# A change to a kernel

A Trainium2 kernel in Tile. Each change is traced through the code before it is run; then its result is given, and at the end why.

## The reference

~~~python
import math
import jax, jax.numpy as jnp
from jax import lax
import numpy as np
D_MODEL = 1024
BATCH = 1
SEQ = 512
DEPTH = 2
HEAD_DIM = 64
MIX_WIDTH = D_MODEL
FOURIER_WIDTH = MIX_WIDTH // 2
N_HEADS = (MIX_WIDTH - FOURIER_WIDTH) // HEAD_DIM
N_KV_HEADS = 2
KV_GROUP = N_HEADS // N_KV_HEADS
WINDOW = 128
BLOCK = 128
ROPE_THETA = 10000.0
D_FF = 2816
CONV_WIDTH = 3
EPS = 1e-6
Q_COLS = N_HEADS * HEAD_DIM
KV_COLS = N_KV_HEADS * HEAD_DIM
IN_COLS = FOURIER_WIDTH + Q_COLS + 2 * KV_COLS
kernel_name = "hybrid_fourier_swa_convffn_encoder"
def rmsnorm(x, g):
    xf = x.astype(jnp.float32)
    y = xf * lax.rsqrt(jnp.mean(xf * xf, axis=-1, keepdims=True) + EPS)
    return (y * g.astype(jnp.float32)).astype(x.dtype)
def rope(x):
    s, d = x.shape[1], x.shape[-1]
    inv_freq = 1.0 / (ROPE_THETA ** (jnp.arange(0, d, 2, dtype=jnp.float32) / d))
    ang = jnp.arange(s, dtype=jnp.float32)[:, None] * inv_freq[None, :]
    cos = jnp.cos(ang)[None, :, None, :]
    sin = jnp.sin(ang)[None, :, None, :]
    xf = x.astype(jnp.float32)
    x1, x2 = xf[..., : d // 2], xf[..., d // 2:]
    return jnp.concatenate([x1 * cos - x2 * sin, x2 * cos + x1 * sin], axis=-1).astype(x.dtype)
def fourier_mix(u, w_f, b_f):
    f = jnp.fft.fft2(u.astype(jnp.float32), axes=(1, 2), norm="ortho").real.astype(u.dtype)
    return f @ w_f + b_f
def windowed_gqa(q, k, v, sink):
    b, s, _, d = q.shape
    nb = s // BLOCK
    qb = q.reshape(b, nb, BLOCK, N_KV_HEADS, KV_GROUP, d)
    pad = ((0, 0), (BLOCK, BLOCK), (0, 0), (0, 0))
    kp, vp = jnp.pad(k, pad), jnp.pad(v, pad)
    kb = jnp.concatenate([kp[:, i * BLOCK: i * BLOCK + s].reshape(b, nb, BLOCK, N_KV_HEADS, d) for i in range(3)], axis=2)
    vb = jnp.concatenate([vp[:, i * BLOCK: i * BLOCK + s].reshape(b, nb, BLOCK, N_KV_HEADS, d) for i in range(3)], axis=2)
    scores = jnp.einsum("bnqkgd,bnjkd->bnkgqj", qb, kb).astype(jnp.float32) / math.sqrt(d)
    blk = jnp.arange(nb)[:, None]
    qpos = blk * BLOCK + jnp.arange(BLOCK)[None, :]
    kpos = blk * BLOCK - BLOCK + jnp.arange(3 * BLOCK)[None, :]
    valid = (kpos[:, None, :] >= 0) & (kpos[:, None, :] < s) & (jnp.abs(qpos[:, :, None] - kpos[:, None, :]) <= WINDOW)
    scores = jnp.where(valid[None, :, None, None], scores, jnp.finfo(jnp.float32).min)
    sink_col = jnp.broadcast_to(sink.astype(jnp.float32).reshape(1, 1, N_KV_HEADS, KV_GROUP, 1, 1), scores.shape[:-1] + (1,))
    probs = jax.nn.softmax(jnp.concatenate([scores, sink_col], axis=-1), axis=-1)[..., :-1]
    out = jnp.einsum("bnkgqj,bnjkd->bnqkgd", probs.astype(v.dtype), vb)
    return out.reshape(b, s, N_HEADS * d)
def dwconv_centred(h, w, bias):
    hp = jnp.pad(h, ((0, 0), (1, 1), (0, 0)))
    return hp[:, :-2] * w[0] + hp[:, 1:-1] * w[1] + hp[:, 2:] * w[2] + bias
def setup_inputs(seed: int = 0) -> dict:
    key = jax.random.key(seed)
    ks = jax.random.split(key, 16)
    f32 = jnp.float32
    res_scale = (2.0 * DEPTH) ** -0.5
    def nrm(k, shape, scale):
        return jax.random.normal(k, shape, f32) * scale
    return {
        "x": nrm(ks[0], (BATCH, SEQ, D_MODEL), 1.0),
        "norm1": 1.0 + nrm(ks[1], (DEPTH, D_MODEL), 0.02),
        "w_in": nrm(ks[2], (DEPTH, D_MODEL, IN_COLS), D_MODEL ** -0.5),
        "w_fourier": nrm(ks[3], (DEPTH, FOURIER_WIDTH, FOURIER_WIDTH), FOURIER_WIDTH ** -0.5),
        "b_fourier": nrm(ks[4], (DEPTH, FOURIER_WIDTH), 0.02),
        "q_norm": 1.0 + nrm(ks[5], (DEPTH, HEAD_DIM), 0.02),
        "k_norm": 1.0 + nrm(ks[6], (DEPTH, HEAD_DIM), 0.02),
        "sink": nrm(ks[7], (DEPTH, N_HEADS), 0.5),
        "g_fourier_out": 1.0 + nrm(ks[8], (DEPTH, FOURIER_WIDTH), 0.02),
        "g_attn_out": 1.0 + nrm(ks[9], (DEPTH, Q_COLS), 0.02),
        "w_o": nrm(ks[10], (DEPTH, MIX_WIDTH, D_MODEL), MIX_WIDTH ** -0.5 * res_scale),
        "norm2": 1.0 + nrm(ks[11], (DEPTH, D_MODEL), 0.02),
        "w_up": nrm(ks[12], (DEPTH, D_MODEL, 2 * D_FF), D_MODEL ** -0.5),
        "conv_w": nrm(ks[13], (DEPTH, CONV_WIDTH, 2 * D_FF), CONV_WIDTH ** -0.5),
        "conv_b": nrm(ks[14], (DEPTH, 2 * D_FF), 0.02),
        "w_down": nrm(ks[15], (DEPTH, D_FF, D_MODEL), D_FF ** -0.5 * res_scale),
    }
def reference(x, norm1, w_in, w_fourier, b_fourier, q_norm, k_norm, sink, g_fourier_out, g_attn_out, w_o, norm2, w_up, conv_w, conv_b, w_down):
    b, s, _ = x.shape
    for l in range(DEPTH):
        h = rmsnorm(x, norm1[l])
        p = h @ w_in[l]
        u = p[..., :FOURIER_WIDTH]
        q = p[..., FOURIER_WIDTH:FOURIER_WIDTH + Q_COLS].reshape(b, s, N_HEADS, HEAD_DIM)
        k = p[..., FOURIER_WIDTH + Q_COLS:FOURIER_WIDTH + Q_COLS + KV_COLS].reshape(b, s, N_KV_HEADS, HEAD_DIM)
        v = p[..., FOURIER_WIDTH + Q_COLS + KV_COLS:].reshape(b, s, N_KV_HEADS, HEAD_DIM)
        y_f = fourier_mix(u, w_fourier[l], b_fourier[l])
        q = rope(rmsnorm(q, q_norm[l]))
        k = rope(rmsnorm(k, k_norm[l]))
        y_a = windowed_gqa(q, k, v, sink[l])
        mix = jnp.concatenate([rmsnorm(y_f, g_fourier_out[l]), rmsnorm(y_a, g_attn_out[l])], axis=-1)
        x = x + mix @ w_o[l]
        h = rmsnorm(x, norm2[l])
        up = dwconv_centred(h @ w_up[l], conv_w[l], conv_b[l])
        gate, val = up[..., :D_FF], up[..., D_FF:]
        x = x + (jax.nn.silu(gate) * val) @ w_down[l]
    return x
_drawn_inputs = setup_inputs
def setup_inputs(seed=0):
    import zlib
    import numpy as np
    out = dict(_drawn_inputs(seed))
    spreads = {}
    factors = {'norm1': 3.169,
     'b_fourier': 3.3,
     'q_norm': 6.724,
     'k_norm': 7.362,
     'sink': 8.0,
     'g_fourier_out': 6.714,
     'g_attn_out': 5.834,
     'norm2': 5.515,
     'conv_b': 5.217}
    for name, (base, spread) in spreads.items():
        noise = np.random.default_rng([zlib.crc32(name.encode()), seed]).standard_normal(out[name].shape)
        drawn = base * np.exp(spread * noise) if base else spread * noise
        out[name] = __import__('jax').numpy.asarray(drawn.astype(out[name].dtype))
    for name, factor in factors.items():
        out[name] = (out[name] * factor).astype(out[name].dtype)
    return out
~~~

## The kernel

This version passes the check below.

~~~python
import math
from contextlib import nullcontext
import concourse.bass as bass
import concourse.tile as tile
from concourse import mybir
from concourse.masks import make_identity
F32 = mybir.dt.float32
F32R = mybir.dt.float32r
I32 = mybir.dt.int32
AF = mybir.ActivationFunctionType
ALU = mybir.AluOpType
AX = mybir.AxisListType
PSUM = bass.MemoryType.PSUM
P = 128
D = 1024
S = 512
L = 2
HD = 64
NH = 8
NKV = 2
KT = D // P
NB = S // P
FW = 512
NF = FW // P
DFF = 2816
FT = DFF // P
EPS = 1e-6
NEG = -1.0e30
NWARM = 10
RATE, STEP0 = 1, 12
FFN_BANKS = ("mm", "mm", "mm", "av", "sc", "sc")
GROUPS = [(0, 8), (8, 8), (16, 6)]
def encoder_kernel(tc, t):
    nc = tc.nc
    ctxs = []
    def pool(**kw):
        cm = tc.tile_pool(**kw)
        ctxs.append(cm)
        return cm.__enter__()
    cp = pool(name="const", bufs=1)
    wp = pool(name="weights", bufs=3)
    tp = pool(name="temps", bufs=2)
    sp = pool(name="small", bufs=2)
    ps = pool(name="psum", bufs=2, space=PSUM)
    dp = pool(name="scratch", bufs=1, space=bass.MemoryType.DRAM)
    uid = [0]
    nps = [0]
    def nm(s):
        uid[0] += 1
        return f"{s}_{uid[0]}"
    def f(x):
        return x.bitcast(F32)
    BANKS = {"mm": 3, "sc": 2, "tp": 2, "av": 1}
    TEMPS = {"act": (1024, 8), "m4": (1024, 5), "slab": (1024, 4), "pT": (2560, 2),
             "tA": (512, 6), "tF": (512, 6), "sq": (512, 2), "praw": (1024, 1)}
    def psum(tag="mm"):
        return ps.tile([P, 512], F32, tag=tag, name=nm("ps"), bufs=BANKS[tag])
    def temp(n, tag, dt=F32):
        size, bufs = TEMPS[tag]
        return tp.tile([P, size], dt, tag=tag, name=nm(tag), bufs=bufs)[:, :n]
    def pair(tag, n=512):
        return temp(2 * n, tag, F32R).rearrange("p (s q) -> p s q", s=2)
    def halves(z):
        return [z[:, s, :] for s in range(2)]
    def act(out, in_, func=AF.Copy, **kw):
        return nc.scalar.activation(out, in_, func, **kw)
    def tt(out, a, b, op, eng=None):
        return (eng or nc.vector).tensor_tensor(out, a, b, op=op)
    def stt(out, a, s, b, op0, op1):
        return nc.vector.scalar_tensor_tensor(out=out, in0=a, scalar=s, in1=b, op0=op0, op1=op1)
    def split(hi, lo, src, scale=None, eng=None):
        if scale is None:
            act(hi, src)
            tt(lo, src, f(hi), ALU.subtract, eng)
        else:
            act(hi, src, scale=scale)
            stt(lo, src, scale, f(hi), ALU.mult, ALU.subtract)
    def put(dst, src, scale=None):
        if len(dst) == 2:
            split(dst[0], dst[1], src, scale=scale)
        else:
            act(dst[0], src, scale=1.0 if scale is None else scale)
    def mm3(out, a, b, start, stop, after=None, **kw):
        with tc.issue_after(after) if after is not None else nullcontext():
            if len(a) == 1:
                nc.tensor.matmul(out, a[0], b[0], start=start, stop=stop, **kw)
                return
            nc.tensor.matmul(out, a[0], b[0], start=start, stop=False, **kw)
            nc.tensor.matmul(out, a[1], b[0], start=False, stop=False, **kw)
            nc.tensor.matmul(out, a[0], b[1], start=False, stop=stop, **kw)
    def wtile():
        return wp.tile([P, 1024], F32, tag="wraw", name=nm("wraw"))
    def wload(src, n, raw=None):
        raw = wtile() if raw is None else raw
        nc.sync.dma_start(raw[:, :n], src)
        return raw[:, :n]
    def wsplit(raw, eng=None, hi_eng=None):
        hi = wp.tile([P, 512], F32R, tag="whi", name=nm("whi"), bufs=5)
        lo = wp.tile([P, 512], F32R, tag="wlo", name=nm("wlo"), bufs=5)
        n = raw.shape[-1]
        if hi_eng is None:
            act(hi[:, :n], raw)
        else:
            hi_eng.tensor_copy(hi[:, :n], raw)
        tt(lo[:, :n], raw, f(hi)[:, :n], ALU.subtract, eng)
        return hi, lo
    def wchunks(src, n, step=512, eng=None):
        raw = wload(src, n)
        return [wsplit(raw[:, c:min(c + step, n)], eng) for c in range(0, n, step)]
    kept = {}
    def presplit(l):
        late = []
        def keep(key, src):
            n = src.shape[-1]
            two = [temp(n, "tA", F32R) for _ in range(2)]
            split(two[0], two[1], src)
            kept[key] = [dp.tile([P, n], F32, tag=f"{key}{s}", name=nm("kept")) for s in range(2)]
            store()
            late.append(lambda: [nc.sync.dma_start(o, f(z)) for o, z in zip(kept[key], two)])
        def store():
            while late:
                late.pop()()
        def cols(src, n, step):
            def load():
                raw = temp(1024, "praw")
                nc.sync.dma_start(raw[:, :n], src)
                return [raw[:, c:c + step] for c in range(0, n, step)]
            return load
        def prepare(kind, raw):
            if kind == "u":
                return fold_wu(raw)
            return fold_wf(raw) if kind == "f" else raw
        jobs = []
        for grp in (1, 0):
            for kk in range(KT // 2):
                jobs.append((cols(t["w_qkv"][l, grp, kk], 768, 384), [f"qkv{grp}{2 * kk + i}" for i in range(2)]))
        for kk in range(KT // 2):
            jobs.append((lambda kk=kk: load_wu(l, kk, temp(1024, "praw")), [f"u{2 * kk + i}" for i in range(2)]))
        for j in range(NF):
            jobs.append((lambda j=j: [load_wf(l, j, temp(1024, "praw"))], [f"f{j}"]))
        for half in range(2):
            for mp in range(KT // 2):
                jobs.append((cols(t["w_o"][l, half, :, mp * 1024:(mp + 1) * 1024], 1024, 512),
                             [f"o{half}{2 * mp + i}" for i in range(2)]))
        got = jobs[0][0]()
        for n, (_, keys) in enumerate(jobs):
            for i, key in enumerate(keys):
                keep(key, prepare(key[0], got[i]))
                if i == len(keys) - 1 and n + 1 < len(jobs):
                    got = jobs[n + 1][0]()
                yield
        store()
        while True:
            yield
    def fetch(key, n=512):
        w = [wp.tile([P, 512], F32R, tag=z, name=nm(z), bufs=5) for z in ("whi", "wlo")]
        for o, z in zip(w, kept[key]):
            nc.sync.dma_start(f(o)[:, :n], z)
        return w
    def rsqrt(ssq, n, inv, tag, bufs=2):
        v, r = [sp.tile([P, n], F32, tag=tag + z, name=nm(tag + z), bufs=bufs) for z in "vr"]
        nc.vector.tensor_scalar(v, ssq, inv, EPS, op0=ALU.mult, op1=ALU.add)
        if n <= NB:
            nc.gpsimd.tensor_tensor(r, v, mhalf[:, :1].to_broadcast([P, n]), op=ALU.pow)
            return r
        q = sp.tile([P, n], F32, tag=tag + "q", name=nm(tag + "q"), bufs=bufs)
        it = sp.tile([P, n], I32, tag=tag + "i", name=nm(tag + "i"), bufs=bufs)
        nc.vector.tensor_scalar(it, v.bitcast(I32), 1, None, op0=ALU.logical_shift_right)
        nc.vector.tensor_scalar(r.bitcast(I32), it, -1, float(0x5F3759DF), op0=ALU.mult, op1=ALU.add)
        for _ in range(3):
            tt(q, r, r, ALU.mult)
            stt(q, q, -0.5, v, ALU.mult, ALU.mult)
            stt(r, q, 1.5, r, ALU.add, ALU.mult)
        return r
    def col_rstd(acc, inv, tag="tp"):
        pt = psum(tag)
        for b in range(NB):
            nc.tensor.matmul(pt[:, 2 * b:2 * b + 2], acc[:, b * P:(b + 1) * P], ones2, start=True, stop=True)
        return rsqrt(pt[:, 0:2 * NB:2], NB, inv, "n")
    def row_rstd(r, tag="tp"):
        pt = psum(tag)
        for b in range(NB):
            nc.tensor.matmul(pt[:, b * P:(b + 1) * P], r[:, b:b + 1].to_broadcast([P, P]), ident, start=True, stop=True)
        rb = cp.tile([P, 512], F32, tag="rb", name=nm("rb"), bufs=2)
        act(rb, pt)
        return rb
    pa = cp.tile([P, 72], F32, tag="pa", name="pa")
    nc.sync.dma_start(pa, t["pa"])
    x = [cp.tile([P, 512], F32, tag=f"x{k}", name=f"x{k}") for k in range(KT)]
    first_w = []
    for k in range(KT):
        nc.sync.dma_start(x[k], t["xT"][k])
        if k % 2 == 0 and k < 6:
            first_w.append(wload(t["w_qkv"][0, 1, k // 2], 768))
    pb = cp.tile([P, 1248], F32, tag="pb", name="pb")
    nc.sync.dma_start(pb, t["pb"])
    pos = [0]
    def cut(src, *shape):
        n = math.prod(shape)
        v = src[:, pos[0]:pos[0] + n]
        pos[0] += n
        d = " ".join("abc"[:len(shape)])
        return v.rearrange(f"p ({d}) -> p {d}", **dict(zip("abc", shape)))
    g1, g2 = cut(pa, L, KT), cut(pa, L, KT)
    gF, gA, bF = cut(pa, L, NF), cut(pa, L, NF), cut(pa, L, NF)
    sink = cut(pa, L, NH)
    pos[0] = 0
    cw, cb = cut(pb, L, 3, 2 * FT), cut(pb, L, 2 * FT)
    qkg = cut(pb, L, 4, HD)
    mask = cut(pb, 3 * P)
    zero = temp(512, "sq")
    nc.vector.memset(zero, 0.0)
    warm = temp(512, "sq", F32R)
    act(warm, zero)
    wps = psum("sc")
    for _ in range(NWARM):
        nc.tensor.matmul(wps, warm[:, :P], warm, start=True, stop=True)
    ident = cp.tile([P, P], F32, tag="ident", name="ident")
    make_identity(nc, ident)
    ones2 = cp.tile([P, 2], F32, tag="ones2", name="ones2")
    nc.vector.memset(ones2, 1.0)
    mhalf = cp.tile([P, 1], F32, tag="mhalf", name="mhalf")
    nc.vector.memset(mhalf, -0.5)
    nsink = cp.tile([P, L, NH], F32, tag="nsink", name="nsink")
    nc.vector.tensor_scalar(nsink, sink, -1.0, None, op0=ALU.mult)
    def load_tables(l):
        rows = t["dft"].rearrange("i p c -> (i p) c")[:, 257:]
        tab = []
        for i in range(2):
            raw = temp(512, "m4") if l else cp.tile([P, 512], F32, tag=f"th{i}", name=nm("tab"))
            nc.sync.dma_start(raw[:, :257], t["dft"][i, :, :257])
            if i == 0:
                nc.vector.memset(raw[:1, 257:512], 0.0)
                nc.sync.dma_start(raw[1:16, 257:512], rows[:15])
                nc.sync.dma_start(raw[16:, 257:512], rows[15:P - 1])
            else:
                nc.sync.dma_start(raw[:, 257:512], rows[P - 1:2 * P - 1])
            if l:
                tab.append([cp.tile([P, 512], F32R, tag=f"t{z}{i}", name=nm("tab")) for z in "hl"])
                split(*tab[i], raw)
            else:
                tab.append([raw])
        raw = temp(258, "m4") if l else cp.tile([P, 258], F32, tag="altr", name=nm("altr"))
        nc.vector.memset(raw, 0.0)
        nc.sync.dma_start(raw[:1], t["alt"])
        alt = raw
        if l:
            alt = cp.tile([P, 258], F32R, tag="altr", name=nm("altr"))
            act(alt, raw)
        raw = temp(512, "m4") if l else cp.tile([P, 512], F32, tag="wt0", name=nm("wt"))
        nc.vector.memset(raw, 0.0)
        nc.sync.dma_start(raw[:1], t["w_fourier"][l, 256:257, :])
        wt = [raw]
        if l:
            wt = [cp.tile([P, 512], F32R, tag=f"wt{z}", name=nm("wt")) for z in range(2)]
            split(*wt, raw)
        return tab, alt, wt
    def add_square(acc, src, first, tag="sq"):
        if first:
            act(acc, src, AF.Square)
        else:
            sq = temp(512, tag)
            act(sq, src, AF.Square)
            tt(acc, acc, sq, ALU.add)
    def norm_tile(k, g, acc):
        a = pair("act")
        split(a[:, 0, :], a[:, 1, :], x[k], scale=g[:, k:k + 1])
        add_square(acc, x[k], k == 0)
        return a
    def accum(tag="acc"):
        return cp.tile([P, 512], F32, tag=tag, name=nm(tag), bufs=1)
    def fold(dst, src):
        nc.vector.tensor_copy(dst[..., 0:257:256], src[..., 0:257:256])
        tt(dst[..., 1:256], src[..., 1:256], src[..., 511:256:-1], ALU.add)
        tt(dst[..., 257:512], src[..., 1:256], src[..., 511:256:-1], ALU.subtract)
    def fold_wu(raw, w=None):
        w = temp(512, "tA") if w is None else w
        fold(w, raw)
        return w
    def wwhole():
        return wp.tile([P, 512], F32, tag="whi", name=nm("whi"), bufs=5)
    def load_wf(l, j, raw=None):
        raw = wtile() if raw is None else raw
        nc.sync.dma_start(raw[:, :512].rearrange("p (z c) -> p z c", z=2),
                          t["w_fold"][l, j].rearrange("p (z c) -> p z c", z=2)[:, :, :256])
        return raw
    def fold_wf(raw, w=None):
        w = temp(512, "tA") if w is None else w
        tt(w[:, :256], raw[:, :256], raw[:, 256:512], ALU.add)
        tt(w[:, 256:], raw[:, :256], raw[:, 256:512], ALU.subtract)
        nc.vector.memset(w[:1, 256:384], 0.0)
        return w
    def load_wu(l, kk, raw=None):
        raw = wtile() if raw is None else raw
        nc.sync.dma_start(raw.rearrange("p (k c) -> p k c", k=2),
                          t["w_in"][l, 2 * kk * P:2 * (kk + 1) * P, 0:FW].rearrange("(k p) c -> p k c", p=P))
        return [raw[:, k * 512:(k + 1) * 512] for k in range(2)]
    LANDED = {3: (0, 0), 4: (1, 1), 5: (0, 1), 6: (1, 0)}
    def pieces(kp):
        for tag, n in (("slab", 2), ("pT", 5), ("m4", 2)):
            for _ in range(TEMPS[tag][1]):
                whole = temp(512 * n, tag, F32R)
                yield from [whole[:, i * 512:(i + 1) * 512] for i in range(n)]
    def seven_gu(b1, b2, room):
        t13, t24 = temp(512, "tF"), temp(512, "tF")
        lo, hi = slice(0, 256), slice(256, 512)
        tt(t13[:, lo], b1[:, hi], b1[:, lo], ALU.subtract)
        tt(t13[:, hi], b2[:, hi], b1[:, hi], ALU.subtract)
        tt(t24[:, lo], t13[:, lo], b2[:, hi], ALU.subtract)
        tt(t24[:, hi], t24[:, lo], b2[:, lo], ALU.add)
        g = {}
        one = next(room)
        g["B11"] = [one[:, lo], one[:, hi]]
        split(*g["B11"], b1[:, lo])
        for src, keys in ((b2, ("B21", "B22")), (t13, ("T1", "T3")), (t24, ("T2", "T4"))):
            two = [next(room), next(room)]
            split(*two, src)
            for key, cols in zip(keys, (lo, hi)):
                g[key] = [z[:, cols] for z in two]
        return g
    def seven_w(l, m, f0, kp):
        n = kp * P
        a, b = [wload(t["w_down"][l, m + i, :, f0 * P:f0 * P + 2 * n], 2 * n) for i in range(2)]
        a11, a12, a21, a22 = a[:, :n], a[:, n:], b[:, :n], b[:, n:]
        yield "X", wsplit(a11), "B11", 0, 0
        s1 = temp(n, "tF")
        tt(s1, a21, a22, ALU.add)
        yield "Y", wsplit(s1), "T1", 1, 1
        s2 = temp(n, "tF")
        tt(s2, a11, s1, ALU.subtract)
        yield "X", wsplit(s2), "T2", 0, 1
        yield "Z", wsplit(a12), "B21", 0, 0
        s3 = temp(n, "tF")
        tt(s3, a11, a21, ALU.subtract)
        yield "X", wsplit(s3), "T3", 1, 1
        s4 = temp(n, "tF")
        tt(s4, a12, s2, ALU.add)
        yield "Y", wsplit(s4), "B22", 0, 1
        yield "X", wsplit(a22), "T4", 1, 0
    acc = accum()
    xg = [norm_tile(k, g1[:, 0, :], acc) for k in range(KT)]
    for l in range(L):
        r1 = col_rstd(acc, 1.0 / D)
        vp = cp.tile([P, NB, P], F32, tag="v", name=nm("v"))
        qraw = {}
        for grp in (1, 0):
            pq = [psum("mm" if b < 3 else "av") for b in range(NB)]
            for kk in range(KT // 2):
                if not l:
                    raw = first_w.pop(0) if first_w else wload(t["w_qkv"][l, grp, kk], 768)
                for k in (2 * kk, 2 * kk + 1):
                    if l:
                        w = fetch(f"qkv{grp}{k}", 384)
                    else:
                        w = wsplit(raw[:, (k % 2) * 384:(k % 2 + 1) * 384], hi_eng=nc.vector if grp == 1 else None)
                    for b in range(NB):
                        mm3(pq[b][:, :384], [xg[k][:, s, b * P:(b + 1) * P] for s in range(2)],
                            [w[s][:, :384] for s in range(2)], k == 0, k == KT - 1)
            if grp:
                rb1 = row_rstd(r1)
            z = temp(1536, "pT").rearrange("p (b c) -> p b c", b=NB)
            n = 256 if grp else 384
            for b in range(NB):
                act(z[:, b, :n], pq[b][:, :n], scale=r1[:, b:b + 1])
                if grp:
                    act(vp[:, b, :], pq[b][:, 256:384], scale=r1[:, b:b + 1])
            for i in range(n // P):
                qraw[(3 if i == 0 else "k") if grp else i] = z[:, :, i * P:(i + 1) * P].rearrange("p b (h d) -> p b h d", h=2)
        hs = {}
        def fold_h(k):
            hr = temp(512, "tF")
            stt(hr, x[k], g1[:, l, k:k + 1], rb1, ALU.mult, ALU.mult)
            if l:
                hf = temp(512, "tF")
                fold(hf, hr)
                hs[k] = halves(pair("slab"))
                split(*hs[k], hf)
                return
            if k % 2 == 0:
                two = temp(1024, "slab")
                hs[k], hs[k + 1] = [two[:, :512]], [two[:, 512:]]
            fold(hs[k][0], hr)
        for k in range(4):
            fold_h(k)
        ra = sp.tile([P, 4, NB, HD], F32, tag="ropetab", name=nm("ropetab"), bufs=1)
        nc.sync.dma_start(ra, t["rope"])
        for i in range(4):
            tt(ra[:, i], ra[:, i], qkg[:, l, i, None, :].to_broadcast([P, NB, HD]), ALU.mult)
        ropeA, ropeB = (ra[:, 0], ra[:, 2]), (ra[:, 1], ra[:, 3])
        dims = dict(b=NB, h=2)
        shape = [P, NB, 2, HD]
        qs_scale = {}
        def prep(us):
            n = len(us)
            ssq = sp.tile([P, n, NB, 2], F32, tag=f"qkssq{n}", name=nm("qkssq"), bufs=1)
            t12 = []
            for i, u in enumerate(us):
                two = temp(1024, "act").rearrange("p (z b h d) -> p z b h d", z=2, **dims)
                act(two[:, 1], qraw[u], AF.Square)
                nc.vector.tensor_reduce(out=ssq[:, i], in_=two[:, 1], axis=AX.X, op=ALU.add)
                t12.append(two)
            r = rsqrt(ssq.rearrange("p n b h -> p (n b h)"), n * NB * 2, 1.0 / HD, f"qk{n}", 1)
            r = r.rearrange("p (n b h) -> p n b h", n=n, h=2)
            nr = sp.tile([P, n, NB, 2], F32, tag=f"qknr{n}", name=nm("qknr"), bufs=1)
            nc.vector.tensor_scalar(nr, r, -1.0 / math.sqrt(HD), None, op0=ALU.mult)
            out = []
            for i, u in enumerate(us):
                t1, t2 = t12[i][:, 0], t12[i][:, 1]
                isk = u == "k"
                src = qraw[u]
                if isk:
                    src = t1
                    tt(t1, qraw[u], r[:, i, :, :, None].to_broadcast(shape), ALU.mult)
                else:
                    qs_scale[u] = nr[:, i]
                for z in range(2):
                    d0, d1 = z * 32, 32 - z * 32
                    tt(t2[:, :, :, d0:d0 + 32], src[:, :, :, d1:d1 + 32],
                       ropeB[isk][:, :, None, d0:d0 + 32].to_broadcast([P, NB, 2, 32]), ALU.mult)
                tt(t1, src, ropeA[isk][:, :, None, :].to_broadcast(shape), ALU.mult)
                tt(t1, t1, t2, ALU.add)
                if isk:
                    kss = []
                    for h in range(2):
                        ks = temp(1024, "m4", F32R).rearrange("p (b s c d) -> p b s c d", b=NB, s=2, c=2)
                        split(ks[:, :, 0], ks[:, :, 1], t1[:, :, h, None, :].to_broadcast([P, NB, 2, HD]))
                        kss.append(ks)
                    out.append(kss)
                    continue
                qs = temp(1024, "m4", F32R).rearrange("p (b h s d) -> p b h s d", s=2, **dims)
                split(qs[:, :, :, 0, :], qs[:, :, :, 1, :], t1)
                out.append(qs)
            return out
        def turn_q(qs, tag):
            o = pair(tag)
            for h in range(2):
                pt = psum("tp")
                for b in range(NB):
                    nc.tensor.transpose(pt[:, b * P:(b + 1) * P], f(qs[:, b, h].rearrange("p s d -> p (s d)")), ident)
                act(o[:, h, :], pt)
            return o
        def turn_k(kss):
            o = [pair("m4") for _ in range(NKV)]
            for h in range(2):
                for s in range(2):
                    pt = psum("tp")
                    for b in range(NB):
                        nc.tensor.transpose(pt[:, b * P:(b + 1) * P],
                                            f(kss[h][:, b, s].rearrange("p c d -> p (c d)")), ident)
                    act(o[h][:, s, :], pt)
            return o
        accA = accum()
        steps = []
        ya = {}
        both_ready = mybir.DependencyInfo(mybir.DependencyClass.Sync, mybir.DependencyReason.DATA)
        def attention(p, first_pair):
            g = p // 2
            py = psum("av")
            stats = [[sp.tile([P, NB], F32, tag=f"{z}{e}", name=nm(z)) for z in ("nmax", "den")] for e in range(2)]
            pT = temp(2560, "pT").rearrange("p (z e b q) -> p z e b q", z=2, e=2, q=P)
            for half in range(2):
                for i in (2 * half, 2 * half + 1):
                    j0, j1 = max(0, i - 1), min(NB - 1, i + 1)
                    n = (j1 - j0 + 1) * P
                    m0 = P if i == 0 else 0
                    b0 = (0, 2, 0, 3)[i]
                    for e in range(2):
                        h = 2 * p + e
                        nmax, den = stats[e]
                        sc = psum("sc")
                        for s in range(2):
                            nc.tensor.matmul(sc[:, :n], qT[p][:, e, i * P:(i + 1) * P], kT[g][:, s, j0 * P:(j1 + 1) * P],
                                             start=s == 0, stop=s == 1)
                        pr = temp(385, "tA")
                        nc.gpsimd.tensor_copy(pr[:, n:n + 1], nsink[:, l, h:h + 1])
                        nc.vector.tensor_tensor_reduce(
                            out=pr[:, :n], in0=sc[:, :n], in1=mask[:, m0:m0 + n], scale=qs_scale[p][:, i, e:e + 1],
                            scalar=nsink[:, l, h:h + 1], op0=ALU.add, op1=ALU.min, accum_out=nmax[:, i:i + 1])
                        act(pr[:, :n + 1], pr[:, :n + 1], AF.Exp, scale=-1.0, bias=nmax[:, i:i + 1], accum_out=den[:, i:i + 1])
                        nc.vector.reciprocal(den[:, i:i + 1], den[:, i:i + 1])
                        nc.gpsimd.tensor_scalar(pr[:, :n], pr[:, :n], den[:, i:i + 1], 1.0, op0=ALU.mult, op1=ALU.mult)
                        pp = psum("tp")
                        for j in range(n // P):
                            tr = nc.tensor.transpose(pp[:, j * P:(j + 1) * P], pr[:, j * P:(j + 1) * P], ident)
                        steps.append(tr.ins)
                        ready = act(pT[:, half, e, b0:b0 + n // P, :].rearrange("p b q -> p (b q)"), pp[:, :n])
                for j in ((0, 1, 2), (1, 2, 3))[half]:
                    i0, i1 = max(2 * half, j - 1), min(2 * half + 1, j + 1)
                    b0 = (0, 2, 0, 3)[i0] + j - max(0, i0 - 1)
                    for e in range(2):
                        pv = nc.tensor.matmul(py[64 * e:64 * e + 64, i0 * P:(i1 + 1) * P], vp[:, j, 64 * g:64 * g + 64],
                                         pT[:, half, e, b0:b0 + 2 * (i1 - i0) + 1:2, :], start=(half, j) == (0, 0),
                                         stop=(half, j) == (1, 3), skip_group_check=True)
                        tc.add_manual_dep(pv.ins, ready.ins.name, both_ready, reason="paired values")
            ya[p] = pair("act")
            split(ya[p][:, 0, :], ya[p][:, 1, :], py, scale=gA[:, l, p:p + 1])
            add_square(accA, py, first_pair)
        if l == 0:
            tabs, alts, wt = load_tables(l)
        kss, qs3 = prep(("k", 3))
        kT = turn_k(kss)
        qT = {3: turn_q(qs3, "m4")}
        pee = [psum(), psum(), psum("av")]
        poo = psum()
        for kk in range(KT // 2):
            if not l:
                wu = load_wu(l, kk)
            for k in (2 * kk, 2 * kk + 1):
                if k >= 4:
                    fold_h(k)
                w = fetch(f"u{k}") if l else [fold_wu(wu[k % 2], wwhole())]
                h = hs[k]
                st, sp_ = k == 0, k == KT - 1
                we = [z[:, 0:258] for z in w]
                wo = [z[:, 256:512] for z in w]
                for m in range(3):
                    mm3(pee[m][:, :258], [z[:, m * P:(m + 1) * P] for z in h], we, st, sp_)
                for m in range(2):
                    mm3(poo[:, m * 256:(m + 1) * 256], [z[:, 256 + m * P:384 + m * P] for z in h], wo,
                        st and m == 0, sp_, skip_group_check=True)
        def tail_out(pe, scale, turned):
            b = halves(tp.tile([P, 2, 258], F32R if l else F32, tag="tail", name=nm("tail"), bufs=2))[:1 + l]
            if turned:
                put([z[:, 1:257] for z in b], pe[2][:, :256], scale)
                put([z[:, :1] for z in b], pe[2][:, 256:257], scale)
            else:
                put(b, pe[2][:, :258], scale)
            return b
        def stage_out(pe, po, scale, turned=False):
            tiles = []
            if not l:
                two = temp(1024, "slab")
            for m in range(2):
                a = halves(pair("slab")) if l else [two[:, m * 512:(m + 1) * 512]]
                put([z[:, :257] for z in a], pe[m][:, :257], scale)
                put([z[:, 257:] for z in a], po[:, m * 256 + 1:(m + 1) * 256], scale)
                tiles.append(a)
            return tiles, tail_out(pe, scale, turned)
        ue, ut = stage_out(pee, poo, 1.0, True)
        for stage in range(2):
            pe = [psum(), psum(), psum("sc")]
            po = psum()
            for m in range(3):
                o = pe[m][:, :258]
                for i in range(2):
                    a, b = (ue, tabs) if stage == 0 else (tabs, ue)
                    mm3(o, [z[:, m * P:(m + 1) * P] for z in a[i]], [z[:, 0:258] for z in b[i]], i == 0, False)
                for z in ut:
                    if stage == 0:
                        c0 = (1, 1 + P, 0)[m]
                        nc.tensor.matmul(o, z[:, c0:c0 + P], alts, start=False, stop=z is ut[-1])
                    else:
                        nc.tensor.matmul(o, alts[:, :P], z, start=False, stop=z is ut[-1])
            for m in range(2):
                for i in range(2):
                    a, b = (ue, tabs) if stage == 0 else (tabs, ue)
                    mm3(po[:, m * 256:(m + 1) * 256], [z[:, 256 + m * P:384 + m * P] for z in a[i]],
                        [z[:, 256:512] for z in b[i]], m == 0 and i == 0, i == 1, skip_group_check=True)
            ue, ut = stage_out(pe, po, 1.0 if stage == 0 else 1.0 / 512.0)
            if stage == 0:
                for p, qs in enumerate(prep((0, 1, 2))):
                    qT[p] = turn_q(qs, "act")
                attention(3, True)
        attention(0, False)
        accF = accum("accF")
        yf = []
        for j in range(NF):
            pu = psum()
            pv = psum()
            c0, c1 = j * P, (j + 1) * P
            w = fetch(f"f{j}") if l else [fold_wf(load_wf(l, j), wwhole())]
            wsum = [[z[:, i * P:(i + 1) * P] for z in w] for i in range(4)]
            for i in range(2):
                mm3(pu[:, :258], wsum[i], [z[:, 0:258] for z in ue[i]], i == 0, False)
            mm3(pu[:, :258], [z[:, c0:c1] for z in wt], ut, False, True)
            for i in range(2):
                mm3(pv[:, :256], wsum[2 + i], [z[:, 256:512] for z in ue[i]], i == 0, i == 1)
            u = temp(258, "tF")
            act(u, pu[:, :258], AF.Identity, bias=bF[:, l, j:j + 1])
            y = temp(512, "tF")
            nc.vector.tensor_copy(y[:, 0:257:256], u[:, 0:257:256])
            tt(y[:, 1:256], u[:, 1:256], pv[:, 1:256], ALU.subtract)
            tt(y[:, 511:256:-1], u[:, 1:256], pv[:, 1:256], ALU.add)
            add_square(accF, y, j == 0, tag="tF")
            yf.append(y)
        rbF = row_rstd(col_rstd(accF, 1.0 / FW, "mm"), "mm")
        ys = []
        for j in range(NF):
            stt(yf[j], yf[j], gF[:, l, j:j + 1], rbF, ALU.mult, ALU.mult)
            a = pair("slab")
            split(a[:, 0, :], a[:, 1, :], yf[j])
            ys.append(a)
        for p in (1, 2):
            attention(p, False)
        nfill = [0]
        def proj(order, src, w, tag):
            o = psum(tag)
            for i, k in enumerate(order):
                after = None
                if src is ys:
                    after = steps[min(STEP0 + nfill[0] // RATE, 31)]
                    nfill[0] += 1
                mm3(o, [z[:, k * P:(k + 1) * P] for z in w], [src[k][:, s, :] for s in range(2)], i == 0, i == NF - 1, after)
            return o
        def wo(half, mp):
            if l:
                return [fetch(f"o{half}{2 * mp + i}") for i in range(2)]
            return wchunks(t["w_o"][l, half, :, mp * 1024:(mp + 1) * 1024], 1024)
        for mp in range(KT // 2):
            for i, w in enumerate(wo(0, mp)):
                m = 2 * mp + i
                tt(x[m], x[m], proj((0, 1, 2, 3), ys, w, "mm"), ALU.add)
        rbA = row_rstd(col_rstd(accA, 1.0 / FW))
        acc2 = accum()
        h2 = []
        for mp in range(KT // 2):
            for i, w in enumerate(wo(1, mp)):
                m = 2 * mp + i
                o = proj((3, 0, 1, 2), ya, w, ("mm", "mm", "mm", "av", "sc", "sc", "mm", "mm")[m])
                ts = temp(512, "tF")
                tt(ts, o, rbA, ALU.mult)
                tt(x[m], x[m], ts, ALU.add)
                h2.append(norm_tile(m, g2[:, l, :], acc2))
        rb2 = row_rstd(col_rstd(acc2, 1.0 / D))
        acc = accum()
        if l == 0:
            tabs, alts, wt = load_tables(1)
        ahead = presplit(l + 1) if l < L - 1 else iter(lambda: 0, 1)
        for f0, nf in GROUPS:
            kp = nf // 2
            room = pieces(kp)
            gu = []
            for n in range(nf):
                fi = f0 + n // 2 + kp * (n % 2)
                ys_ = []
                for z in range(2):
                    m = fi + z * FT
                    w = wchunks(t["w_up"][l, m], 1024)
                    nps[0] += 1
                    o = psum(FFN_BANKS[nps[0] % len(FFN_BANKS)])
                    for k in range(KT):
                        mm3(o, [q[:, (k % 4) * P:(k % 4 + 1) * P] for q in w[k // 4]], [h2[k][:, s, :] for s in range(2)],
                            k == 0, k == KT - 1)
                    u = temp(512, "tF")
                    tt(u, o, rb2, ALU.mult)
                    y = temp(512, "tF")
                    act(y, u, AF.Identity, scale=cw[:, l, 1, m:m + 1], bias=cb[:, l, m:m + 1])
                    stt(y[:, 1:], u[:, :-1], cw[:, l, 0, m:m + 1], y[:, 1:], ALU.mult, ALU.add)
                    stt(y[:, :-1], u[:, 1:], cw[:, l, 2, m:m + 1], y[:, :-1], ALU.mult, ALU.add)
                    ys_.append(y)
                    if (2 * n + z) % 3 == 2:
                        next(ahead)
                act(ys_[0], ys_[0], AF.Silu)
                tt(ys_[0], ys_[0], ys_[1], ALU.mult)
                if n % 2 == 0:
                    upper = ys_[0]
                else:
                    gu.append(seven_gu(upper, ys_[0], room))
            nxt = []
            for mp in range(KT // 2):
                for _ in range(4):
                    next(ahead)
                xy, zz = [psum(FFN_BANKS[(nps[0] + i) % len(FFN_BANKS)]) for i in (1, 2)]
                nps[0] += 2
                bank = dict(X=xy[:, :256], Y=xy[:, 256:], Z=zz[:, :256])
                for i, (b, w, g, r, c) in enumerate(seven_w(l, 2 * mp, f0, kp)):
                    m, q0 = 2 * mp + r, 256 * c
                    for k in range(kp):
                        mm3(bank[b], [z[:, k * P:(k + 1) * P] for z in w], gu[k][g], k == 0 and i in (0, 3), k == kp - 1,
                            skip_group_check=True)
                    tt(x[m][:, q0:q0 + 256], x[m][:, q0:q0 + 256], bank[b], ALU.add)
                    if l == L - 1 and f0 + nf == FT and i in LANDED:
                        m, q0 = 2 * mp + LANDED[i][0], 256 * LANDED[i][1]
                        nc.sync.dma_start(t["out"][m, :, q0:q0 + 256], x[m][:, q0:q0 + 256])
                if l < L - 1 and f0 + nf == FT:
                    nxt += [norm_tile(m, g1[:, l + 1, :], acc) for m in (2 * mp, 2 * mp + 1)]
        xg = nxt
    for cm in reversed(ctxs):
        cm.__exit__(None, None, None)
def _layout(inp):
    import numpy as np
    f32 = np.float32
    a = {k: np.asarray(v) for k, v in inp.items()}
    o = {}
    o["xT"] = a["x"][0].T.reshape(KT, P, S)
    def cols(v, n):
        return v.reshape(L, n, P).transpose(2, 0, 1)
    qn, kn = a["q_norm"], a["k_norm"]
    sw = lambda v: np.concatenate([v[:, HD // 2:], v[:, :HD // 2]], axis=1)
    inv_freq = 1.0 / (10000.0 ** (np.arange(0, HD, 2, dtype=f32) / f32(HD)))
    ang = np.arange(S, dtype=f32)[:, None] * inv_freq.astype(f32)[None, :]
    c, s = np.cos(ang), np.sin(ang)
    blk = lambda v: v.reshape(NB, P, HD).transpose(1, 0, 2)
    q, k = np.arange(P)[:, None], np.arange(P)[None, :]
    def pack(*vs):
        return np.concatenate([v.reshape(P, -1) for v in vs], axis=1)
    o["pa"] = pack(
        cols(a["norm1"], KT), cols(a["norm2"], KT), cols(a["g_fourier_out"], NF), cols(a["g_attn_out"], NF),
        cols(a["b_fourier"], NF), np.broadcast_to(a["sink"][None], (P, L, NH)))
    o["pb"] = pack(
        a["conv_w"].reshape(L, 3, 2 * FT, P).transpose(3, 0, 1, 2), cols(a["conv_b"], 2 * FT),
        np.broadcast_to(np.stack([qn, sw(qn), kn, sw(kn)], axis=1)[None], (P, L, 4, HD)),
        np.concatenate([np.where(k >= q, 0.0, NEG), np.zeros((P, P)), np.where(k <= q, 0.0, NEG)], axis=1))
    o["rope"] = np.stack([blk(np.concatenate(z, axis=1)) for z in ((c, c), (-s, s), (c, c), (-s, s))], axis=1)
    o["w_in"] = a["w_in"]
    o["w_fourier"] = a["w_fourier"]
    wf = a["w_fourier"]
    fold = np.zeros((L, 4, P, 2, FW), f32)
    for i in range(2):
        fold[:, i, :, 0] = wf[:, i * P:(i + 1) * P]
        r = FW - (i * P + np.arange(P))
        ok = r < FW
        fold[:, i, ok, 1] = wf[:, r[ok]]
        r = 1 + i * P + np.arange(P)
        ok = r < FW // 2
        fold[:, 2 + i, ok, 0] = wf[:, r[ok]]
        fold[:, 2 + i, ok, 1] = wf[:, FW - r[ok]]
    o["w_fold"] = fold.reshape(L, 4, P, 2, NF, P).transpose(0, 4, 2, 3, 1, 5).reshape(L, NF, P, 2 * FW)
    o["w_o"] = a["w_o"].reshape(L, 2, NF, P, KT, P).transpose(0, 1, 3, 4, 2, 5).reshape(L, 2, P, KT * NF * P)
    wq = a["w_in"][:, :, FW:].reshape(L, KT // 2, 2, P, 2, 384)
    o["w_qkv"] = wq.transpose(0, 4, 1, 3, 2, 5).reshape(L, 2, KT // 2, P, 768)
    o["w_up"] = a["w_up"].reshape(L, KT, P, 2 * FT, P).transpose(0, 3, 2, 1, 4).reshape(L, 2 * FT, P, KT * P)
    o["w_down"] = a["w_down"].reshape(L, FT, P, KT, P).transpose(0, 3, 2, 1, 4).reshape(L, KT, P, FT * P)
    dft = np.zeros((2, P, 512))
    r = np.arange(256)[:, None]
    dft[:, :, 0:257] = np.cos(2 * np.pi * ((r * np.arange(257)) % 512) / 512).reshape(2, P, 257)
    dft[:, :, 257:512] = np.sin(2 * np.pi * (((r + 1) * np.arange(1, 256)) % 512) / 512).reshape(2, P, 255)
    o["dft"] = dft
    o["alt"] = np.where(np.arange(258) % 2 == 0, 1.0, -1.0)[None]
    return {k: np.ascontiguousarray(v, dtype=f32) for k, v in o.items()}
def kernel(**inputs):
    import numpy as _np
    import concourse.bacc as _bacc
    from concourse.bass_utils import run_bass_kernel_spmd as _run
    nc = _bacc.Bacc("TRN2", target_bir_lowering=False, num_devices=1)
    arrays, t = {}, {}
    for name, a in _layout(inputs).items():
        arrays[f"in_{name}_dram"] = a
        t[name] = nc.dram_tensor(f"in_{name}_dram", a.shape, _mybir_dt(a), kind="ExternalInput").ap()
    t["out"] = nc.dram_tensor("out_0_dram", (KT, P, S), F32, kind="ExternalOutput").ap()
    with tile.TileContext(nc, schedule_with_timeline_sim=True) as tc:
        encoder_kernel(tc, t)
    r = _run(nc, [arrays], core_ids=[0])
    out = _np.asarray(r.results[0]["out_0_dram"])
    return _np.ascontiguousarray(out.reshape(D, S).T).reshape(1, S, D)
def _mybir_dt(a):
    return mybir.dt.from_np(a.dtype)
~~~

## The check

Each version is built for the chip and then run in the instruction-level simulator with its race detector on. The run must end, and the outputs must be finite and agree with the reference within bounds. A version can fail by a data race, a semaphore race, a deadlock, NaN or inf, wrong values, a read of memory that it has not written, or a refusal by the build. The simulator fills memory that was never written with NaN and refuses most reads of bytes that still belong to an earlier tile. Tile gives a tile its slot at its first write; tiles of one tag take their slots in the order in which the code first writes them, while other ready work may be reordered; a deadlock over slots is found when the kernel is built.

## Change 1, to the kernel above

~~~diff
--- before.py
+++ after.py
@@ -52,7 +52,7 @@
         return x.bitcast(F32)
     BANKS = {"mm": 3, "sc": 2, "tp": 2, "av": 1}
     TEMPS = {"act": (1024, 8), "m4": (1024, 5), "slab": (1024, 4), "pT": (2560, 2),
-             "tA": (512, 6), "tF": (512, 6), "sq": (512, 2), "praw": (1024, 1)}
+             "tA": (512, 6), "tF": (512, 6), "sq": (512, 2), "praw": (512, 2)}
     def psum(tag="mm"):
         return ps.tile([P, 512], F32, tag=tag, name=nm("ps"), bufs=BANKS[tag])
     def temp(n, tag, dt=F32):
@@ -120,35 +120,29 @@
         def store():
             while late:
                 late.pop()()
-        def cols(src, n, step):
-            def load():
-                raw = temp(1024, "praw")
-                nc.sync.dma_start(raw[:, :n], src)
-                return [raw[:, c:c + step] for c in range(0, n, step)]
-            return load
-        def prepare(kind, raw):
-            if kind == "u":
-                return fold_wu(raw)
-            return fold_wf(raw) if kind == "f" else raw
+        def load(src):
+            raw = temp(512, "praw")[:, :src.shape[-1]]
+            nc.sync.dma_start(raw, src)
+            return raw
         jobs = []
         for grp in (1, 0):
-            for kk in range(KT // 2):
-                jobs.append((cols(t["w_qkv"][l, grp, kk], 768, 384), [f"qkv{grp}{2 * kk + i}" for i in range(2)]))
-        for kk in range(KT // 2):
-            jobs.append((lambda kk=kk: load_wu(l, kk, temp(1024, "praw")), [f"u{2 * kk + i}" for i in range(2)]))
+            for k in range(KT):
+                c = (k % 2) * 384
+                jobs.append((f"qkv{grp}{k}", lambda g=grp, k=k, c=c: load(t["w_qkv"][l, g, k // 2, :, c:c + 384])))
+        for k in range(KT):
+            jobs.append((f"u{k}", lambda k=k: load(t["w_in"][l, k * P:(k + 1) * P, 0:FW])))
         for j in range(NF):
-            jobs.append((lambda j=j: [load_wf(l, j, temp(1024, "praw"))], [f"f{j}"]))
+            jobs.append((f"f{j}", lambda j=j: load_wf(l, j, temp(512, "praw"))))
         for half in range(2):
-            for mp in range(KT // 2):
-                jobs.append((cols(t["w_o"][l, half, :, mp * 1024:(mp + 1) * 1024], 1024, 512),
-                             [f"o{half}{2 * mp + i}" for i in range(2)]))
-        got = jobs[0][0]()
-        for n, (_, keys) in enumerate(jobs):
-            for i, key in enumerate(keys):
-                keep(key, prepare(key[0], got[i]))
-                if i == len(keys) - 1 and n + 1 < len(jobs):
-                    got = jobs[n + 1][0]()
-                yield
+            for m in range(KT):
+                jobs.append((f"o{half}{m}", lambda h=half, m=m: load(t["w_o"][l, h, :, m * 512:(m + 1) * 512])))
+        got = jobs[0][1]()
+        for n, (key, _) in enumerate(jobs):
+            raw = got
+            if n + 1 < len(jobs):
+                got = jobs[n + 1][1]()
+            keep(key, fold_wu(raw) if key[0] == "u" else fold_wf(raw) if key[0] == "f" else raw)
+            yield
         store()
         while True:
             yield
@@ -648,8 +642,7 @@
                     stt(y[:, 1:], u[:, :-1], cw[:, l, 0, m:m + 1], y[:, 1:], ALU.mult, ALU.add)
                     stt(y[:, :-1], u[:, 1:], cw[:, l, 2, m:m + 1], y[:, :-1], ALU.mult, ALU.add)
                     ys_.append(y)
-                    if (2 * n + z) % 3 == 2:
-                        next(ahead)
+                    next(ahead)
                 act(ys_[0], ys_[0], AF.Silu)
                 tt(ys_[0], ys_[0], ys_[1], ALU.mult)
                 if n % 2 == 0:
@@ -658,7 +651,7 @@
                     gu.append(seven_gu(upper, ys_[0], room))
             nxt = []
             for mp in range(KT // 2):
-                for _ in range(4):
+                if mp == 0:
                     next(ahead)
                 xy, zz = [psum(FFN_BANKS[(nps[0] + i) % len(FFN_BANKS)]) for i in (1, 2)]
                 nps[0] += 2
~~~

### Trace

1. The hunks, in order.
 - `TEMPS`: `"praw"` goes from (1024, 1) to (512, 2), an SBUF tag in pool `temps`.
 - `presplit`: `cols` and `prepare` go. A new `load(src)` takes one `praw` tile and issues one DMA. Jobs become one key each instead of one or two. The loop now issues the load of job n+1 before `keep` of job n, and yields once per job.
 - FFN up loop: `next(ahead)` runs on every (n, z) instead of every third.
 - FFN down loop: four `next(ahead)` per `mp` become one, at `mp == 0` only.

2. Space. Old `praw`: 1024 × 4 × 1 = 4096 bytes per partition. New: 512 × 4 × 2 = 4096. There is no growth.

3. Does every job still run before layer 1 fetches? Jobs: qkv 2 × 8 = 16, u 8, f 4, o 2 × 8 = 16, total 44. One `next` covers one job, since each loop trip ends at `yield`. The last job's DRAM store sits in `late`, and the `store()` after the loop runs only on the 45th `next`. Calls: group (0, 8) gives 16 + 1 = 17, group (8, 8) gives 17, group (16, 6) gives 12 + 1 = 13, total 47. After two groups 34 calls have run, so the 45th is the eleventh in the third group's up loop (n = 5, z = 0). It flushes `o17`. Calls 46 and 47 meet `while True: yield`. The old count was 14 + 48 = 62, also enough. Every `kept[...]` is therefore written in program order before any layer 1 `fetch`.

4. In layer 1, `ahead` is `iter(lambda: 0, 1)`, which returns 0 and never meets its sentinel 1. The extra calls there do nothing and raise no StopIteration.

5. Are the sources the same bytes? qkv: the old load took 768 columns of `[l, grp, kk]` and cut at 0 and 384. The new one takes `[l, g, k // 2, :, c:c + 384]` with `c = (k % 2) * 384`. For k = 5 that is kk = 2, columns 384 to 767, the old second piece. u: the old `load_wu` put rows `2*kk*P + i*P` into piece i. The new one takes rows `k*P:(k+1)*P`, the same for k = 2kk + i. o: the old piece i of `mp*1024` starts at `(2mp+i)*512`, and the new one starts at `m*512`. Keys match: `qkv{grp}{k}`, `u{k}`, `f{j}`, `o{half}{m}`, all of which `fetch` asks for.

6. Late binding of loop variables in the lambdas: each passes what varies as a default (`g=grp, k=k, c=c`, `j=j`, `h=half, m=m`), and `l` is an argument of `presplit`. No lambda sees a later value.

7. Shapes in a 512-wide tile. `load` slices `[:, :src.shape[-1]]`, which is 384 or 512, and the DMA fills exactly that slice; `split` reads exactly that slice, since `keep` takes `n = src.shape[-1]`. For u, `fold` reads columns 0 to 511, all written. For f, `load_wf` is given a 512-wide raw and writes `raw[:, :512]` as z = 2 by 256; `fold_wf` reads 0:256 and 256:512. The old 1024-wide f tile used only its first 512 columns, so nothing falls outside. No unwritten byte is read.

8. Kind dispatch: `key[0]` is "q", "u", "f" or "o". Only "u" and "f" fold, as `prepare` did. The operands are the same copies, adds and subtracts on SBUF with the same dtypes; the DMA is F32 to F32 from `nc.sync`, so no cast is asked of that queue.

9. Is a `praw` slot overwritten while still in use? The first `next` writes raw 0 into one slot and raw 1 into the other, then runs `keep` of job 0. The second writes raw 2, which needs raw 0's slot. Raw 0's last readers are the activation to hi and the subtract to lo in `keep("qkv10")`, traced one trip earlier. At trip n the load of n+1 takes the slot of n−1, whose `split` or fold was traced at trip n−1. Tile orders that DMA behind those readers. At the last trip, n = 43, no further load is made. Only two tiles are live at any point, equal to `bufs`.

10. Could the earlier prefetch close a cycle with tag `tA`, given that loads and stores share the sync queue? At trip n the order is: load n+1, fold n if any, split n, store n−1. Load n+1 waits for split n−1, or for fold n−1 in a u or f job. For plain jobs split n−1 takes two of six `tA` slots, last held by job n−4, whose store was traced at trip n−3. For u and f, three tiles per job make it job n−3, whose store was traced at trip n−2. Both stores stand before load n+1 in the code. At the q to u boundary, live tiles are the two pending, the fold and the two new ones, five of six. Each wait points backwards, so no cycle forms.

11. Store ordering: `late.pop()()` writes hi and lo of the previous job to their DRAM tiles, and the lambda closes over that call's own `key` and `two`. The completion and the later fetch are ordered through the DRAM tile's dependency. The Trainium skill's DMA page warns that one queue does not order a DMA reading what an earlier DMA wrote; the tracked tile adds that semaphore wait.

12. Neighbours on engines. The denser `next` puts one activation, one or more Vector ops and three DMAs between a conv step and the next up tile. These touch `praw`, `tA` and DRAM only; the conv step uses `tF`, `wraw`, `whi`, `wlo` and PSUM. No tag is shared there. Layer 1's `pr` tiles in `tA` are first written after the 45th call's store, so those slots are released by traced work. No PSUM tile changes hands and no numeric operation is altered.

13. Weighing. The riskiest new access is the load of job n+1 into the slot of job n−1. It is closed by `"praw": (512, 2)` together with `keep` of n−1 having been traced a trip earlier. The next riskiest is the call count, 47 against the 45 needed. No fault was found, so the forecast is a pass.

Verdict before the run: it passes the check (chance of passing: 94 in 100).

### Result

The version passed the check. It also gave the right result on a Trainium2 chip.

## Why change 1 passed

A near version produced NaN or inf:

~~~text
NonfiniteError: kept_1238_5485 has 65536 nan elements, 100%
~~~

From that version to this one:

~~~diff
--- before.py
+++ after.py
@@ -652,4 +652,6 @@
             nxt = []
             for mp in range(KT // 2):
+                if mp == 0:
+                    next(ahead)
                 xy, zz = [psum(FFN_BANKS[(nps[0] + i) % len(FFN_BANKS)]) for i in (1, 2)]
                 nps[0] += 2
~~~

The change could most easily have broken at the last job. Each of the first 44 `next(ahead)` calls runs one `keep`, and `keep` only queues its DRAM writes in `late`; they are issued by the following `keep`, or, after the loop, by the bare `store()`. There are 44 jobs, so `o17` reaches DRAM only on call 45. Here the up loops make 16 + 16 + 12 = 44 calls and `if mp == 0:` adds one per group, giving 47. Call 45 falls in the third group's up loop.

The near version lacks those two lines and makes exactly 44 calls. All 44 `keep` bodies run, but the writes of `o17` stay in `late`. Layer 1 still runs `fetch(f"o{half}{2 * mp + i}")` with half 1, mp 3, i 1, and reads two DRAM tiles that nothing wrote.

The message fits: 65536 = 128 × 512 elements, 100% NaN, in a tile named `kept`. That shape excludes the `qkv` tiles (128 × 384 = 49152). The name does not give the key, so `o17` comes from the call count. The deciding rules are the code's delayed store and the check's rule that unwritten memory holds NaN.

The trace in hindsight. Step 3 decided it: 44 jobs, a flush on the 45th `next`, 47 calls, with the 45th at n = 5, z = 0 of the third group. All of these recount correctly, and so does the old total of 14 + 48 = 62. Step 13 rightly names the 47 against 45 margin, though it ranks it second to slot reuse; the near version shows the count to be the sharper edge.

Step 12 is false at the ends: "three DMAs" per call. The first call issues two loads and no store, and calls 44 and 45 issue two stores and no load. Nothing depends on it. The pass settles the slot-cycle doubt of step 10 for this build and the store-to-fetch order of step 11 for this run.

To carry over. When a change alters how often a generator with delayed stores is advanced, count the `next` calls against the jobs plus the extra call that flushes the last store, before the first read of what it stores.
